# A change to a kernel

A Trainium2 kernel in Tile. Each change is traced through the code before it is run; then its result is given, and at the end why.

## The inputs

From the reference program:

~~~python
D_MODEL = 1024
BATCH = 1
SEQ = 1024
DEPTH = 1
DEC_BATCH = 8
DEC_SEQ = 1
PAST_LEN = 8192
PAGE_SIZE = 128
EXPAND = 2
D_MIX = EXPAND * D_MODEL
W_A = D_MIX // 2
W_B = D_MIX - W_A
CONV_WIDTH = 31
B_HEADS = 8
B_HEAD_DIM = W_B // B_HEADS
CHUNK = 128
D_IN = 3 * W_A + 3 * W_B
EPS = 1e-6
kernel_name = "hybrid_conv_chunkgmlp_decode_step"
_first_inputs = setup_inputs
_narrow_inputs = setup_inputs
~~~

The reference program's inputs, by name, type and shape:

~~~text
x_prompt: float32 [1, 1024, 1024]
x_sample: float32 [8, 1, 1024]
state_conv: float32 [1, 8, 30, 1024]
norm_g: float32 [1, 1024]
w_in: float32 [1, 1024, 6144]
conv_w: float32 [1, 31, 1024]
conv_b: float32 [1, 1024]
a_ln_g: float32 [1, 1024]
a_ln_b: float32 [1, 1024]
b_ln_g: float32 [1, 1024]
b_ln_b: float32 [1, 1024]
w_s: float32 [1, 8, 128, 128]
b_s: float32 [1, 8, 128]
w_out: float32 [1, 2048, 1024]
final_g: float32 [1024]
~~~

## The kernel

This version passes the check below.

~~~python
from collections import deque
from contextlib import ExitStack
import concourse.bass as bass
import concourse.tile as tile
from concourse import mybir
from concourse._compat import with_exitstack
from concourse.masks import make_identity
F32 = mybir.dt.float32
F32R = mybir.dt.float32r
AF = mybir.ActivationFunctionType
ALU = mybir.AluOpType
D = 1024
NP_ = 1024
NS = 8
NT = NP_ + NS
KT = 8
NG = 3
GW = NT // NG
WD = (128, 128, GW - 256)
CW = 31
H = CW - 1
EPS = 1e-6
WARM = 11
LAG = 2
PEWAIT = 2.5
UB = 4256
@with_exitstack
def body(ctx, tc, x_p, x_s, xT, w_in, w_out, state, stateT, conv_w, vecs, wsT, w00, b_s,
         yT, csT, cs_s, cv_p, cv_s):
    nc = tc.nc
    cpool = ctx.enter_context(tc.tile_pool(name="cpool", bufs=1))
    pool = ctx.enter_context(tc.tile_pool(name="pool", bufs=1))
    psp = ctx.enter_context(tc.tile_pool(name="psp", bufs=8, space=bass.MemoryType.PSUM))
    def U(shape, name, dt=F32):
        return pool.tile(shape, dt, tag="u", name=name, bufs=16)
    def BIG(shape, name, dt=F32):
        return pool.tile(shape, dt, tag="big", name=name, bufs=9)
    def HW(name):
        return pool.tile([128, KT, 2, GW], F32R, tag="hw", name=name, bufs=3)
    def MS(name):
        return psp.tile([128, 512], F32, tag="bank", name=name)
    def ZP(name):
        return [MS(f"{name}_{g}") for g in range(NG)]
    def C(shape, name, dt=F32):
        return cpool.tile(shape, dt, name=name)
    V = nc.vector
    A = nc.scalar
    T = nc.tensor
    G = nc.gpsimd
    ident = C([128, 128], "ident")
    make_identity(nc, ident)
    ones_m = C([128, 128], "ones_m")
    G.memset(ones_m, 1.0 / D)
    nhalf = C([128, 16], "nhalf")
    G.memset(nhalf, -0.5)
    vec = C([128, 7, 8], "vec")
    cw = C([128, 8, CW], "cw")
    w00t = C([8, 8], "w00t")
    dW = C([8, 8, 8], "dW")
    csmp = C([128, 8, 8], "csmp")
    small = C([128, 40], "small")
    st6 = C([128, 8, 4, 6], "st6")
    st6s = C([8, 2, 6], "st6s")
    mv = C([128, 9, 2], "mv")
    rs = C([128, 3, 9], "rs")
    CB, AG, AB, BG, BB, NGC, FG = range(7)
    est = {"pe": 0.0, "dve": 0.0}
    def dve(c):
        est["dve"] = max(est["dve"], est["pe"]) + c
    fill = deque()
    def pump(margin=1.0):
        while fill and est["dve"] < est["pe"] + margin:
            kind, cost, fn = fill[0]
            if kind == "pe" and margin < 1e8 and est["pe"] < est["dve"] + PEWAIT:
                return
            fill.popleft()
            fn()
            if kind == "pe":
                est["pe"] += cost
            else:
                dve(cost)
    steps = []
    a_k = [("gl", "val")]
    def pair(k):
        steps.extend([("gl", k), ("val", k)])
    def bpair(h):
        steps.extend([("bg", h), ("bu", h)])
    pair(0)
    for q in range(4):
        steps.extend([("v", 2 * q), ("v", 2 * q + 1)])
        pair(q + 1)
    bpair(0); pair(5); bpair(1); pair(6); bpair(2); pair(7)
    for h in range(3, 8):
        bpair(h)
    steps.extend(("ag", k) for k in range(8))
    N_IN = len(steps)
    steps.extend(("o", (g, half, nt)) for g in range(NG) for half in (1, 0) for nt in range(8))
    base = {"val": 0, "gl": 8, "ag": 16, "bu": 24, "v": 32, "bg": 40}
    NST = len(steps)
    wr, wh, wl = {}, {}, {}
    def load_w(s):
        if s < NST:
            kind, k = steps[s]
            wr[s] = U([128, KT * 128], f"wr{s}")
            src = w_out[k[1], k[2]] if kind == "o" else w_in[base[kind] + k]
            nc.sync.dma_start(wr[s], src.rearrange("p k n -> p (k n)"))
    def split_w(s):
        if s < NST:
            r = wr.pop(s)
            wh[s] = U([128, KT * 128], f"wh{s}", F32R)
            A.activation(wh[s], r, AF.Copy)
            wl[s] = U([128, KT * 128], f"wl{s}", F32R)
            V.tensor_tensor(out=wl[s], in0=r, in1=wh[s], op=ALU.subtract)
            dve(1.15)
    hx = [HW(f"hx{g}") for g in range(NG)]
    xt = {}
    def load_x(i):
        g, c = divmod(i, 3)
        n = WD[c]
        r = g * GW + 128 * c
        xt[i] = U([n, D], f"x{i}")
        if i < 8:
            nc.sync.dma_start(xt[i], x_p[r:r + n, :])
        else:
            nc.sync.dma_start(xt[i][:n - NS, :], x_p[r:, :])
            nc.sync.dma_start(xt[i][n - NS:, :], x_s)
    def rstd_x(i):
        n = WD[i % 3]
        junk = U([n, D], f"xj{i}") if i < 3 else xjunk[:n]
        A.activation(junk, xt[i], AF.Square, accum_out=small[:n, i:i + 1])
        V.tensor_scalar(out=small[:n, 10 + i:11 + i], in0=small[:n, i:i + 1], scalar1=1.0 / D,
                        scalar2=EPS, op0=ALU.mult, op1=ALU.add)
        G.tensor_tensor(out=small[:n, 20 + i:21 + i], in0=small[:n, 10 + i:11 + i],
                        in1=nhalf[:n, :1], op=ALU.pow)
        return small[:n, 20 + i:21 + i]
    xg = {}
    def load_xg(g, q):
        n = 3 if q < 2 else 2
        xg[g, q] = U([128, 3, GW], f"xg{g}_{q}")
        nc.sync.dma_start(xg[g, q][:, :n, :],
                          xT[384 * q:384 * q + 128 * n, g * GW:(g + 1) * GW].rearrange("(t p) s -> p t s", p=128))
    xr = {}
    def bcast_x(g):
        p = MS(f"xr{g}")
        for c, n in enumerate(WD):
            i = 3 * g + c
            T.matmul(p[:, 128 * c:128 * c + n], lhsT=small[:n, 20 + i:21 + i].to_broadcast([n, 128]),
                     rhs=ident[:n, :n], start=True, stop=True)
            xt.pop(i)
        xr[g] = p[:, :GW]
    def prep_x(g, q):
        n = 3 if q < 2 else 2
        t = xg.pop((g, q))
        for k in range(n):
            V.scalar_tensor_tensor(out=t[:, k, :], in0=t[:, k, :], scalar=vec[:, NGC, 3 * q + k:3 * q + k + 1],
                                   in1=xr[g], op0=ALU.mult, op1=ALU.mult)
        xg[g, q] = t
        A.activation(hx[g][:, 3 * q:3 * q + n, 0, :], t[:, :n, :], AF.Copy)
    def low_x(g, q):
        n = 3 if q < 2 else 2
        t = xg.pop((g, q))
        hv = hx[g][:, 3 * q:3 * q + n, 0, :]
        V.tensor_tensor(out=hx[g][:, 3 * q:3 * q + n, 1, :], in0=t[:, :n, :], in1=hv, op=ALU.subtract)
    zp = {}
    def mm(s, kts, groups, out=None):
        for kt in kts:
            cs = slice(kt * 128, kt * 128 + 128)
            for (w, e, first, last) in ((wh[s], 0, kt == 0, False), (wh[s], 1, False, False),
                                        (wl[s], 0, False, kt == KT - 1)):
                for g in groups:
                    T.matmul(zp[s][g][:, :GW], lhsT=w[:, cs], rhs=hx[g][:, kt, e, :],
                             start=first, stop=last)
                    est["pe"] += 0.1434
    def done_mm(s):
        wh.pop(s)
        wl.pop(s)
    sig, apad, cc, bg_t, t2, sgt = {}, {}, {}, {}, {}, {}
    vn = {}
    mixb = {}
    vs_ = {}
    Ssum = [None]
    def get_c(k):
        if k // 2 not in cc:
            cc[k // 2] = BIG([128, 2, NT], f"c{k // 2}")
        return cc[k // 2][:, k % 2, :]
    def conv_items(k):
        ap = apad[k]
        st = {}
        def start():
            c = get_c(k)
            st["c"] = c
            st["b"] = U([128, NP_], f"accb{k}")
            A.activation(c[:, :NP_], ap[:, 0:NP_], AF.Identity, scale=cw[:, k, 0:1],
                         bias=vec[:, CB, k:k + 1])
            A.activation(st["b"], ap[:, 1:1 + NP_], AF.Copy, scale=cw[:, k, 1:2])
            V.scalar_tensor_tensor(out=c[:, NP_:], in0=ap[:, H + NP_:H + NT], scalar=cw[:, k, H:CW],
                                   in1=csmp[:, k, :], op0=ALU.mult, op1=ALU.add)
        fill.append(("dve", 0.1, start))
        def tap(j):
            def f():
                o = st["c"][:, :NP_] if j % 2 == 0 else st["b"]
                V.scalar_tensor_tensor(out=o, in0=ap[:, j:j + NP_], scalar=cw[:, k, j:j + 1],
                                       in1=o, op0=ALU.mult, op1=ALU.add)
            return f
        for j in range(2, CW):
            fill.append(("dve", 1.2, tap(j)))
        def fin():
            c = st["c"]
            V.tensor_tensor(out=c[:, :NP_], in0=c[:, :NP_], in1=st["b"], op=ALU.add)
            apad.pop(k)
        fill.append(("dve", 1.15, fin))
        def acc():
            if k == 0:
                return
            if k == 1:
                Ssum[0] = U([128, NT], "ssum")
                V.tensor_tensor(out=Ssum[0], in0=get_c(0), in1=get_c(1), op=ALU.add)
            else:
                V.tensor_tensor(out=Ssum[0], in0=Ssum[0], in1=get_c(k), op=ALU.add)
        fill.append(("dve", 1.15 if k else 0.0, acc))
    ln = {}
    def ln_items():
        def mean():
            ln["m"] = U([128, NT], "lnmean")
            for g in range(NG):
                p = MS(f"lnm{g}")
                T.matmul(p[:, :GW], lhsT=ones_m, rhs=Ssum[0][:, g * GW:(g + 1) * GW], start=True, stop=True)
                A.activation(ln["m"][:, g * GW:(g + 1) * GW], p[:, :GW], AF.Copy)
            ln["q"] = U([128, NT], "lnq")
        fill.append(("pe", 1.8, mean))
        def cen(k):
            def f():
                c = get_c(k)
                V.tensor_tensor(out=c, in0=c, in1=ln["m"], op=ALU.subtract)
                if k == 0:
                    A.activation(ln["q"], c, AF.Square)
                else:
                    ln["s", k] = U([128, NT], f"lns{k}")
                    A.activation(ln["s", k], c, AF.Square)
            return f
        def qacc(k):
            def f():
                V.tensor_tensor(out=ln["q"], in0=ln["q"], in1=ln.pop(("s", k)), op=ALU.add)
            return f
        for k in range(8):
            fill.append(("dve", 1.15, cen(k)))
            if k >= 2:
                fill.append(("dve", 1.15, qacc(k - 1)))
        fill.append(("dve", 1.15, qacc(7)))
        def var():
            p = MS("lnv")
            for c in range(9):
                n = 128 if c < 8 else NS
                T.matmul(p[:n, c:c + 1], lhsT=ln["q"][:, 128 * c:128 * c + n], rhs=ones_m[:, :1],
                         start=True, stop=True)
            V.tensor_scalar(out=rs[:, 0, :8], in0=p[:, :8], scalar1=EPS, scalar2=None, op0=ALU.add)
            V.tensor_scalar(out=rs[:NS, 0, 8:9], in0=p[:NS, 8:9], scalar1=EPS, scalar2=None, op0=ALU.add)
            G.tensor_tensor(out=rs[:, 1, :8], in0=rs[:, 0, :8], in1=nhalf[:, :8], op=ALU.pow)
            G.tensor_tensor(out=rs[:NS, 1, 8:9], in0=rs[:NS, 0, 8:9], in1=nhalf[:NS, :1], op=ALU.pow)
            est["dve"] = max(est["dve"], est["pe"]) + 4.0
        fill.append(("pe", 2.0, var))
        def bc():
            ln["r"] = U([128, NT], "lnr")
            for q in range(3):
                p = MS(f"lnb{q}")
                w = 512 if q < 2 else NS
                for c in range(4 * q, min(4 * q + 4, 9)):
                    n = 128 if c < 8 else NS
                    o = 128 * (c - 4 * q)
                    T.matmul(p[:, o:o + n], lhsT=rs[:n, 1, c:c + 1].to_broadcast([n, 128]),
                             rhs=ident[:n, :n], start=True, stop=True)
                A.activation(ln["r"][:, 512 * q:512 * q + w], p[:, :w], AF.Copy)
            est["dve"] = max(est["dve"], est["pe"]) + 2.5
        fill.append(("pe", 2.0, bc))
        def nrm(k):
            def f():
                c = get_c(k)
                V.tensor_tensor(out=c, in0=c, in1=ln["r"], op=ALU.mult)
                A.activation(c, c, AF.Silu, scale=vec[:, AG, k:k + 1], bias=vec[:, AB, k:k + 1])
                ln["a", k] = True
            return f
        for k in range(8):
            fill.append(("dve", 1.15, nrm(k)))
    def v_transposes(k, vt):
        j, e = divmod(k, 2)
        if k == 0:
            vs_["t"] = U([NS, D], "vsm")
        vsm = vs_["t"]
        if e == 0:
            vn[j] = BIG([128, 8, 256], f"vn{j}")
        def part(q):
            def f():
                p = MS(f"vp{k}_{q}")
                if q < 2:
                    pv = p.rearrange("p (c d) -> p c d", c=4)
                    for c in range(4):
                        t0 = 128 * (4 * q + c)
                        T.transpose(pv[:, c, :], vt[:, t0:t0 + 128], ident)
                    A.activation(vn[j][:, 4 * q:4 * q + 4, 128 * e:128 * e + 128], pv, AF.Copy)
                else:
                    T.transpose(p[:NS, :128], vt[:, NP_:], ident)
                    A.activation(vsm[:, 128 * k:128 * k + 128], p[:NS, :128], AF.Copy)
                est["pe"] += 0.44
            return f
        return [part(0), part(1), part(2)]
    def v_stats(j):
        nc.sync.dma_start(cv_p[:, 256 * j:256 * j + 256], vn[j][:, 7, :])
        for c in range(8):
            V.bn_stats(st6[:, c, j, :], vn[j][:, c, :])
        dve(8 * 0.35)
    def v_aggr():
        nc.sync.dma_start(cv_s, vs_["t"])
        for c in range(8):
            V.bn_aggr(mv[:, c, :], st6[:, c, :, :])
        for q in range(2):
            V.bn_stats(st6s[:, q, :], vs_["t"][:, 512 * q:512 * q + 512])
        V.bn_aggr(mv[:NS, 8, :], st6s)
        dve(4.0)
        for (n, a, b) in ((128, 0, 8), (NS, 8, 9)):
            V.tensor_scalar(out=rs[:n, 0, a:b], in0=mv[:n, a:b, 1], scalar1=EPS, scalar2=None, op0=ALU.add)
            G.tensor_tensor(out=rs[:n, 1, a:b], in0=rs[:n, 0, a:b], in1=nhalf[:n, :b - a], op=ALU.pow)
        for (n, a, b) in ((128, 0, 8), (NS, 8, 9)):
            V.scalar_tensor_tensor(out=rs[:n, 2, a:b], in0=mv[:n, a:b, 0], scalar=-1.0, in1=rs[:n, 1, a:b],
                                   op0=ALU.mult, op1=ALU.mult)
    def v_norm(j, queue):
        def one(c):
            return lambda: A.activation(vn[j][:, c, :], vn[j][:, c, :], AF.Identity, scale=rs[:, 1, c:c + 1],
                                        bias=rs[:, 2, c:c + 1])
        queue.extend(one(c) for c in range(8))
        if j == 0:
            queue.append(lambda: A.activation(vs_["t"], vs_["t"], AF.Identity, scale=rs[:NS, 1, 8:9], bias=rs[:NS, 2, 8:9]))
    def gate_head(h):
        j, e = divmod(h, 2)
        t = U([128, NT], f"t2_{h}")
        t2[h] = t
        def part(q):
            def f():
                p = MS(f"gp{h}_{q}")
                if q < 2:
                    pv = p.rearrange("p (c d) -> p c d", c=4)
                    for c in range(4):
                        T.matmul(pv[:, c, :], lhsT=vn[j][:, 4 * q + c, 128 * e:128 * e + 128],
                                 rhs=wst[:, h, :], start=True, stop=True)
                    V.scalar_tensor_tensor(
                        out=t[:, 512 * q:512 * q + 512].rearrange("p (c d) -> p c d", c=4), in0=pv,
                        scalar=vec[:, BG, h:h + 1], in1=cg[:, h:h + 1, :].to_broadcast([128, 4, 128]),
                        op0=ALU.mult, op1=ALU.add)
                    dve(0.65)
                    est["pe"] += 0.87
                else:
                    T.matmul(p[:, :NS], lhsT=vs_["t"][:, 128 * h:128 * h + 128], rhs=dW[:, h, :],
                             start=True, stop=True)
                    V.scalar_tensor_tensor(
                        out=t[:, NP_:], in0=p[:, :NS], scalar=vec[:, BG, h:h + 1],
                        in1=cg[:, h, 0:1].to_broadcast([128, NS]), op0=ALU.mult, op1=ALU.add)
                    dve(0.15)
                    est["pe"] += 0.22
            return f
        return [part(0), part(1), part(2)]
    def evac(s):
        kind, k = steps[s]
        z = [b[:, :GW] for b in zp.pop(s)]
        def act(t, func):
            for g in range(NG):
                A.activation(t[:, g * GW:(g + 1) * GW], z[g], func)
        def mul(out, t):
            for g in range(NG):
                V.tensor_tensor(out=out[:, g * GW:(g + 1) * GW], in0=z[g], in1=t[:, g * GW:(g + 1) * GW], op=ALU.mult)
            dve(1.3)
        if kind == "gl":
            sig[k] = U([128, NT], f"sig{k}")
            act(sig[k], AF.Sigmoid)
            return []
        if kind == "val":
            ap = U([128, H + NT], f"apad{k}")
            apad[k] = ap
            V.memset(ap[:, :H], 0.0)
            mul(ap[:, H:], sig.pop(k))
            conv_items(k)
            if k == 7:
                ln_items()
            nc.sync.dma_start(csT[128 * k:128 * k + 128, :], ap[:, NP_:])
            return []
        if kind == "v":
            vt = U([128, NT], f"vt{k}")
            act(vt, AF.Copy)
            out = v_transposes(k, vt)
            if k % 2:
                out.append(lambda: v_stats(k // 2))
            if k == 7:
                out.append(v_aggr)
            return out
        if kind == "bg":
            bg_t[k] = U([128, NT], f"sgb{k}")
            act(bg_t[k], AF.Silu)
            return gate_head(k)
        if kind == "bu":
            g = bg_t.pop(k)
            mul(g, g)
            if k % 2 == 0:
                mixb[k // 2] = BIG([128, 2, NT], f"mb{k // 2}")
            V.tensor_tensor(out=mixb[k // 2][:, k % 2, :], in0=g, in1=t2.pop(k), op=ALU.mult)
            dve(1.15)
            return []
        if kind == "ag":
            sgt[k] = U([128, NT], f"sga{k}")
            act(sgt[k], AF.Silu)
            def fin():
                c = get_c(k)
                V.tensor_tensor(out=c, in0=c, in1=sgt.pop(k), op=ALU.mult)
            fill.append(("dve", 1.15, fin))
            return []
    m_ = {}
    yt = {}
    osq = {}
    po = {}
    def mixsrc(half, kt):
        return (mixb if half else cc)[kt // 2][:, kt % 2, :]
    def prep_m(g, half, kt):
        if kt == 0:
            m_[g, half] = HW(f"m{g}_{half}")
        m = m_[g, half]
        src = mixsrc(half, kt)[:, g * GW:(g + 1) * GW]
        A.activation(m[:, kt, 0, :], src, AF.Copy)
        V.tensor_tensor(out=m[:, kt, 1, :], in0=src, in1=m[:, kt, 0, :], op=ALU.subtract)
        dve(0.45)
    def mmo(s, kts):
        _, (g, half, nt) = steps[s]
        m = m_[g, half]
        z = po[g, nt]
        for kt in kts:
            cs = slice(kt * 128, kt * 128 + 128)
            for (w, e) in ((wh[s], 0), (wh[s], 1), (wl[s], 0)):
                T.matmul(z, lhsT=w[:, cs], rhs=m[:, kt, e, :], start=(half == 1 and kt == 0 and e == 0 and w is wh[s]),
                         stop=(half == 0 and kt == KT - 1 and w is wl[s]))
                est["pe"] += 0.1434
    def load_xr(g):
        for q in range(3):
            n = 3 if q < 2 else 2
            yt[g, q] = U([128, 3, GW], f"yt{g}_{q}")
            nc.sync.dma_start(yt[g, q][:, :n, :],
                              xT[384 * q:384 * q + 128 * n, g * GW:(g + 1) * GW].rearrange("(t p) s -> p t s", p=128))
    def evac_o(g, nt):
        y = yt[g, nt // 3][:, nt % 3, :]
        V.tensor_tensor(out=y, in0=po.pop((g, nt)), in1=y, op=ALU.add)
        if nt == 0:
            osq[g] = U([128, 3, GW], f"osq{g}")
        q = osq[g]
        A.activation(q[:, nt if nt < 2 else 2 - nt % 2, :], y, AF.Square)
        if 0 < nt < 7:
            V.tensor_tensor(out=q[:, 0, :], in0=q[:, 0, :], in1=q[:, 2 - nt % 2, :], op=ALU.add)
        dve(0.9)
    CH = ((0, 128), (128, 128), (256, GW - 256))
    def stat_o(g):
        p = MS(f"ov{g}")
        for c, (o, n) in enumerate(CH):
            for e in range(2):
                T.matmul(p[:n, c:c + 1], lhsT=osq[g][:, e, o:o + n], rhs=ones_m[:, :1], start=e == 0, stop=e == 1)
        V.tensor_scalar(out=rs[:, 0, 0:2], in0=p[:, 0:2], scalar1=EPS, scalar2=None, op0=ALU.add)
        V.tensor_scalar(out=rs[:CH[2][1], 0, 2:3], in0=p[:CH[2][1], 2:3], scalar1=EPS, scalar2=None, op0=ALU.add)
        G.tensor_tensor(out=rs[:, 1, 0:3], in0=rs[:, 0, 0:3], in1=nhalf[:, :3], op=ALU.pow)
    def bcast_o(g):
        p = MS(f"ob{g}")
        for c, (o, n) in enumerate(CH):
            T.matmul(p[:, o:o + n], lhsT=rs[:n, 1, c:c + 1].to_broadcast([n, 128]), rhs=ident[:n, :n],
                     start=True, stop=True)
        po[g, "r"] = p[:, :GW]
    def norm_o(g, nts):
        for nt in nts:
            y = yt[g, nt // 3][:, nt % 3, :]
            V.scalar_tensor_tensor(out=y, in0=y, scalar=vec[:, FG, nt:nt + 1], in1=po[g, "r"], op0=ALU.mult,
                                   op1=ALU.mult)
            def put(nt=nt, y=y):
                nc.sync.dma_start(yT[128 * nt:128 * nt + 128, g * GW:(g + 1) * GW], y)
            if g < 2:
                outq.append(put)
            else:
                put()
            dve(0.5)
    outq = deque()
    with tc.manual_schedule():
        load_x(0)
        load_x(1)
        load_x(2)
        load_w(0)
        nc.sync.dma_start(vec, vecs)
        load_x(3)
        load_x(4)
        load_x(5)
        load_w(1)
        load_xg(1, 0)
        load_xg(1, 1)
        load_xg(1, 2)
        warm = MS("warm")
        for _ in range(WARM):
            T.matmul(warm[:, :128], lhsT=ones_m, rhs=ident, start=True, stop=True)
        xjunk = U([128, D], "xjunk")
        dg = U([128, 3, 128], "dg")
        for i in range(3):
            r = rstd_x(i)
            n = WD[i]
            V.tensor_scalar(out=dg[:n, i, :n], in0=ident[:n, :n], scalar1=r, scalar2=None, op0=ALU.mult)
        split_w(0)
        def t0(kt):
            p = MS(f"xd{kt}")
            for i in range(3):
                n = WD[i]
                T.matmul(p[:, 128 * i:128 * i + n], lhsT=xt[i][:, 128 * kt:128 * kt + 128], rhs=dg[:n, i, :n],
                         start=True, stop=True)
            est["pe"] += 0.65
            A.activation(hx[0][:, kt, 0, :], p[:, :GW], AF.Copy, scale=vec[:, NGC, kt:kt + 1])
            V.scalar_tensor_tensor(out=hx[0][:, kt, 1, :], in0=p[:, :GW], scalar=vec[:, NGC, kt:kt + 1],
                                   in1=hx[0][:, kt, 0, :], op0=ALU.mult, op1=ALU.subtract)
        zp[0] = ZP("zp0")
        extra = {2: [lambda: rstd_x(3)], 3: [lambda: rstd_x(4)], 4: [lambda: rstd_x(5)], 5: [lambda: split_w(1)]}
        for kt in range(8):
            t0(kt)
            if kt >= LAG:
                mm(0, [kt - LAG], [0])
            for f in extra.get(kt, ()):
                f()
        for i in range(6, 9):
            load_x(i)
        for q in range(3):
            load_xg(2, q)
        load_w(2)
        nc.sync.dma_start(cw, conv_w)
        bcast_x(1)
        mm(0, range(8 - LAG, 8), [0])
        prep_x(1, 0)
        zp[1] = ZP("zp1")
        prep_x(1, 1)
        rstd_x(6)
        low_x(1, 0)
        mm(1, range(0, 8), [0])
        prep_x(1, 2)
        rstd_x(7)
        low_x(1, 1)
        mm(0, range(0, 3), [1])
        rstd_x(8)
        low_x(1, 2)
        mm(0, range(3, 6), [1])
        bcast_x(2)
        mm(0, range(6, 8), [1])
        prep_x(2, 0)
        prep_x(2, 1)
        low_x(2, 0)
        mm(1, range(0, 8), [1])
        prep_x(2, 2)
        low_x(2, 1)
        low_x(2, 2)
        mm(0, range(0, 8), [2])
        load_w(3)
        split_w(2)
        evac(0)
        done_mm(0)
        wst = U([128, 8, 128], "wst")
        nc.sync.dma_start(wst, wsT)
        nc.sync.dma_start(w00t, w00.to_broadcast([8, 8]))
        bsb = U([128, 8, 128], "bsb")
        nc.sync.dma_start(bsb, b_s.to_broadcast([128, 8, 128]))
        stt = BIG([128, 8, 8, H], "stt")
        nc.sync.dma_start(stt, stateT)
        mm(1, range(0, 8), [2])
        G.affine_select(out=wst, in_=wst, pattern=[[0, 8], [1, 128]], compare_op=ALU.is_ge, fill=0.0,
                        base=0, channel_multiplier=-1)
        V.tensor_tensor(out=stt, in0=stt, in1=cw[:, :, None, :H].to_broadcast([128, 8, 8, H]), op=ALU.mult)
        V.tensor_reduce(out=csmp, in_=stt, axis=mybir.AxisListType.X, op=ALU.add)
        V.tensor_tensor(out=csmp, in0=csmp, in1=vec[:, CB, :, None].to_broadcast([128, 8, 8]), op=ALU.add)
        V.tensor_tensor(out=dW, in0=ident[:8, None, :8].to_broadcast([8, 8, 8]),
                        in1=w00t[:, :, None].to_broadcast([8, 8, 8]), op=ALU.mult)
        dve(5.0)
        nc.sync.dma_start(cs_s, state[:, 1:, :])
        cg = U([128, 8, 128], "cg")
        def make_c():
            for q in range(2):
                p = MS(f"rsum{q}")
                T.matmul(p, lhsT=ones_m, rhs=wst[:, 4 * q:4 * q + 4, :], start=True, stop=True)
                est["pe"] += 0.86
                for e in range(4):
                    h = 4 * q + e
                    V.tensor_scalar(out=cg[:, h, :], in0=p[:, 128 * e:128 * e + 128],
                                    scalar1=vec[:, BB, h:h + 1], scalar2=float(D), op0=ALU.mult, op1=ALU.mult)
            V.tensor_tensor(out=cg, in0=cg, in1=bsb, op=ALU.add)
            dve(3.0)
        afill = deque()
        for s in range(2, N_IN):
            zp[s] = ZP(f"zp{s}")
            last = s == N_IN - 1
            if not last:
                mm(s, [0], range(NG))
            else:
                mm(s, range(0, 4), [0])
            work = list(evac(s - 1))
            done_mm(s - 1)
            if s == 2:
                work.append(make_c)
            load_w(s + 2)
            split_w(s + 1)
            if last:
                load_w(s + 3)
                split_w(s + 2)
            pump()
            if last:
                mm(s, range(4, 8), [0])
                for kt in range(8):
                    prep_m(0, 1, kt)
                for g in (1, 2):
                    mm(s, range(0, 4), [g])
                    pump()
                    mm(s, range(4, 8), [g])
                    pump()
                continue
            mm(s, [1], range(NG))
            pump()
            mm(s, [2], range(NG))
            pump()
            for i, kt in enumerate(range(3, 8)):
                if i < len(work):
                    work[i]()
                for _ in range(2):
                    if afill:
                        afill.popleft()()
                pump()
                mm(s, [kt], range(NG))
                pump()
            if steps[s] == ("gl", 4):
                for j in range(4):
                    v_norm(j, afill)
        evac(N_IN - 1)
        done_mm(N_IN - 1)
        for kt in range(8):
            fill.append(("dve", 0.0, lambda kt=kt: prep_m(0, 0, kt)))
        pend = None
        for s in range(N_IN, NST):
            _, (g, half, nt) = steps[s]
            if half == 1:
                po[g, nt] = MS(f"po{g}_{nt}")[:, :GW]
            mmo(s, range(0, 2))
            if s > N_IN:
                done_mm(s - 1)
            if pend:
                evac_o(*pend)
                pend = None
            load_w(s + 3)
            split_w(s + 2)
            if half == 0 and nt == 0:
                load_xr(g)
            for _ in range(2):
                if outq:
                    outq.popleft()()
            if half == 0 and nt == 0:
                m_.pop((g, 1))
            mmo(s, range(2, 5))
            pump(8.0)
            if half == 1:
                if g > 0 and nt == 1:
                    stat_o(g - 1)
                if g > 0 and nt == 2:
                    bcast_o(g - 1)
                if g > 0 and 3 <= nt < 7:
                    norm_o(g - 1, (2 * nt - 6, 2 * nt - 5))
                if g > 0:
                    prep_m(g, 0, nt)
                elif nt == 7:
                    pump(1e9)
            elif g < 2:
                prep_m(g + 1, 1, nt)
            mmo(s, range(5, 8))
            pump(8.0)
            if half == 0:
                pend = (g, nt)
        evac_o(*pend)
        stat_o(2)
        bcast_o(2)
        norm_o(2, range(8))
_INS = ["x_p", "x_s", "xT", "w_in", "w_out", "state", "stateT", "conv_w", "vecs", "wsT", "w00", "b_s"]
_OUTS = [("yT", (1024, 1032)), ("csT", (1024, 38)), ("cs_s", (8, 29, 1024)), ("cv_p", (128, 1024)),
         ("cv_s", (8, 1024))]
def kernel(x_prompt, x_sample, state_conv, norm_g, w_in, conv_w, conv_b, a_ln_g, a_ln_b, b_ln_g, b_ln_b,
           w_s, b_s, w_out, final_g):
    import numpy as np
    import concourse.bacc as bacc
    from concourse.bass_utils import run_bass_kernel_spmd
    def col(v):
        return np.asarray(v).reshape(8, 128).T
    xp = np.asarray(x_prompt)[0]
    xs = np.asarray(x_sample)[:, 0, :]
    st = np.asarray(state_conv)[0]
    ws = np.asarray(w_s)[0]
    arr = {
        "x_p": xp,
        "x_s": xs,
        "xT": np.concatenate([xp, xs], axis=0).T,
        "w_in": np.asarray(w_in)[0].reshape(8, 128, 48, 128).transpose(2, 1, 0, 3),
        "w_out": np.asarray(w_out)[0].reshape(2, 8, 128, 8, 128).transpose(0, 3, 2, 1, 4),
        "state": st,
        "stateT": st.transpose(2, 0, 1).reshape(8, 128, 8, 30).transpose(1, 0, 2, 3),
        "conv_w": np.asarray(conv_w)[0].T.reshape(8, 128, 31).transpose(1, 0, 2),
        "vecs": np.stack([col(v) for v in (conv_b, a_ln_g, a_ln_b, b_ln_g, b_ln_b, norm_g, final_g)], axis=1),
        "wsT": ws.transpose(2, 0, 1),
        "w00": ws[:, 0, 0].reshape(1, 8),
        "b_s": np.asarray(b_s).reshape(1, 8, 128),
    }
    arr = {k: np.ascontiguousarray(v) for k, v in arr.items()}
    nc = bacc.Bacc("TRN2", target_bir_lowering=False, num_devices=1)
    args = [nc.dram_tensor(n, arr[n].shape, mybir.dt.from_np(arr[n].dtype), kind="ExternalInput").ap() for n in _INS]
    args += [nc.dram_tensor(n, s, F32, kind="ExternalOutput").ap() for n, s in _OUTS]
    with tile.TileContext(nc) as tc:
        body(tc, *args)
    r = run_bass_kernel_spmd(nc, [arr], core_ids=[0]).results[0]
    y = np.ascontiguousarray(r["yT"].T)
    cs = np.ascontiguousarray(r["csT"].T)
    return (y[:1024].reshape(1, 1024, 1024), y[1024:].reshape(8, 1, 1024),
            cs[:30].reshape(1, 1, 30, 1024), np.concatenate([r["cs_s"], cs[30:, None]], axis=1)[None],
            r["cv_p"].reshape(1, 1, 128, 1024), r["cv_s"].reshape(1, 8, 1, 1024))
~~~

## The check

Each version is built for the chip and then run in the instruction-level simulator with its race detector on. The run must end, and the outputs must be finite and agree with the reference within bounds. A version can fail by a data race, a semaphore race, a deadlock, NaN or inf, wrong values, a read of memory that it has not written, or a refusal by the build. The simulator fills memory that was never written with NaN and refuses most reads of bytes that still belong to an earlier tile. Tile gives a tile its slot at its first write; tiles of one tag take their slots in the order in which the code first writes them, while other ready work may be reordered; a deadlock over slots is found when the kernel is built.

## Change 1, to the kernel above

~~~diff
--- before.py
+++ after.py
@@ -118,7 +118,7 @@
         g, c = divmod(i, 3)
         n = WD[c]
         r = g * GW + 128 * c
-        xt[i] = U([n, D], f"x{i}")
+        xt[i] = (U if i < 6 else BIG)([n, D], f"x{i}")
         if i < 8:
             nc.sync.dma_start(xt[i], x_p[r:r + n, :])
         else:
@@ -128,15 +128,15 @@
         n = WD[i % 3]
         junk = U([n, D], f"xj{i}") if i < 3 else xjunk[:n]
         A.activation(junk, xt[i], AF.Square, accum_out=small[:n, i:i + 1])
-        V.tensor_scalar(out=small[:n, 10 + i:11 + i], in0=small[:n, i:i + 1], scalar1=1.0 / D,
-                        scalar2=EPS, op0=ALU.mult, op1=ALU.add)
+        (V if i < 6 else G).tensor_scalar(out=small[:n, 10 + i:11 + i], in0=small[:n, i:i + 1], scalar1=1.0 / D,
+                                          scalar2=EPS, op0=ALU.mult, op1=ALU.add)
         G.tensor_tensor(out=small[:n, 20 + i:21 + i], in0=small[:n, 10 + i:11 + i],
                         in1=nhalf[:n, :1], op=ALU.pow)
         return small[:n, 20 + i:21 + i]
     xg = {}
     def load_xg(g, q):
         n = 3 if q < 2 else 2
-        xg[g, q] = U([128, 3, GW], f"xg{g}_{q}")
+        xg[g, q] = BIG([128, 3, GW], f"xg{g}_{q}")
         nc.sync.dma_start(xg[g, q][:, :n, :],
                           xT[384 * q:384 * q + 128 * n, g * GW:(g + 1) * GW].rearrange("(t p) s -> p t s", p=128))
     xr = {}
@@ -488,9 +488,9 @@
         load_x(4)
         load_x(5)
         load_w(1)
-        load_xg(1, 0)
-        load_xg(1, 1)
-        load_xg(1, 2)
+        for q in range(3):
+            load_xg(1, q)
+            load_x(6 + q)
         warm = MS("warm")
         for _ in range(WARM):
             T.matmul(warm[:, :128], lhsT=ones_m, rhs=ident, start=True, stop=True)
@@ -519,25 +519,23 @@
                 mm(0, [kt - LAG], [0])
             for f in extra.get(kt, ()):
                 f()
-        for i in range(6, 9):
-            load_x(i)
         for q in range(3):
             load_xg(2, q)
         load_w(2)
         nc.sync.dma_start(cw, conv_w)
         bcast_x(1)
         mm(0, range(8 - LAG, 8), [0])
+        rstd_x(6)
         prep_x(1, 0)
         zp[1] = ZP("zp1")
+        rstd_x(7)
         prep_x(1, 1)
-        rstd_x(6)
         low_x(1, 0)
         mm(1, range(0, 8), [0])
+        rstd_x(8)
         prep_x(1, 2)
-        rstd_x(7)
         low_x(1, 1)
         mm(0, range(0, 3), [1])
-        rstd_x(8)
         low_x(1, 2)
         mm(0, range(3, 6), [1])
         bcast_x(2)
~~~

### Trace

1. The diff in order.
 - `load_x`: x6, x7, x8 move from tag "u" (16 slots) to tag "big" (9 slots).
 - `rstd_x`: for i = 6, 7, 8 the mult/add on `small` moves from VectorE to GpSimd.
 - `load_xg`: all six xg tiles (g = 1, 2; q = 0..2) move from "u" to "big".
 - Prologue: the xg1 loads now alternate with the x6..x8 loads on the sync queue.
 - After the t0 loop: the old loop that loaded x6..x8 is removed.
 - `rstd_x(6)`, `rstd_x(7)`, `rstd_x(8)` each move a few lines earlier.

2. Slot size of "big". Older tiles: vn is 8·256·4 = 8192 B, c and mb are 2·1032·4 = 8256 B, stt is 8·8·30·4 = 7680 B. The new ones: x is 1024·4 = 4096 B, xg is 3·344·4 = 4128 B. The largest stays 8256 B. In "u" the largest is apad, (30+1032)·4 = 4248 B, and it is untouched. Neither pool grows, so no space sum is needed.

3. Can "big" run out of slots in the prologue? First writes in code order: xg1_0, x6, xg1_1, x7, xg1_2, x8 take six. `load_xg(2, q)` for q = 0..2 takes three more. That is exactly nine, so no DMA on the sync queue waits for a slot up to here. The tenth is stt, whose DMA is written after `mm(0, range(0, 8), [2])`.

4. Does stt wait on something written later than itself? Last readers: x6 in the Square of `rstd_x(6)`, x7 and x8 likewise, xg1_0 in `low_x(1, 0)`, xg1_1 in `low_x(1, 1)`, xg1_2 in `low_x(1, 2)`, xg2_q in `low_x(2, q)`. All are written before stt. `xt.pop(i)` in `bcast_x` only drops a dictionary entry; its matmul reads `small` and `ident`. None of the nine has a reader after stt, so whichever slot stt takes is released by earlier work. The wait has no cycle.

5. Steady state of "big". After stt come c0 (conv start from the evacuation of val 0), vn0, vn1 and so on. The peak before any mixb tile is at most stt + 4 vn + 4 c = 9, but stt is last read by the `tensor_reduce` before the main loop. By mb0 at ("bu", 0) the set is at most 4 vn + 4 c + mb0 = 9. mb1 comes at ("bu", 2), after heads 0 and 1 have finished vn0. No prologue tile lives that far, so the change adds nothing to this peak.

6. Tag "u". Before the t0 loop it now has x0..x5, wr0, wr1 = 8, then xj0..xj2, dg, wh0, wl0, with wr0 dead after its split; xjunk comes at kt = 2. That is 15 at once at the most, counting the dead ones; wh1 and wl1 come at kt = 5, when wr0, xj0..xj2 have no readers left. The next "u" load is wr2, after the loop, when x0..x2 and dg are finished too. Removing nine tiles from this tag only lowers the demand. xjunk is still first written at `rstd_x(3)`, before `rstd_x(6)`.

7. Does the loading order on sync block anything? The x6..x8 DMAs now sit before the xg2 loads and `load_w(2)`. All take free slots. The sync queue issues them without depending on a compute result. wr2 is first read in `split_w(2)`, far later.

8. Who writes x6..x8 before `rstd_x`? `load_x(6 + q)` in the prologue. For i = 8, g = 2, c = 2: n = 344 − 256 = 88, r = 688 + 256 = 944, `x_p[944:]` has 80 rows and `x_s` 8 rows, covering partitions 0..87. The Square reads exactly [88, 1024]. For i = 6 and 7: r = 688 and 816, n = 128, last row 943, inside x_p. With the old loop removed, each is loaded once and none is missing. Fully covered.

9. The xg tiles: q = 2 writes only two of three t-blocks, and `prep_x` and `low_x` use `[:, :n, :]` with n = 2. The unwritten third block is not read. The rows for q = 2 are 768..1023, within xT.

10. The GpSimd `tensor_scalar`. Operands are `small[:n, i]` and `small[:n, 10 + i]`, both SBUF fp32, with immediates 1/1024 and 1e-6. The Trainium skill forbids GpSimd PSUM operands, and there are none here. Is the input ready? ScalarE's `accum_out` writes column i, and Tile orders this cross-engine read after it. The next instruction on GpSimd is the pow reading column 10 + i. The skill's GPSIMD reference warns that consecutive Pool instructions are no barrier between cores; here each core reads only partitions that it wrote itself, and Tile tracks the dependence in any case. The arithmetic is the same mult then add, in fp32.

11. Does moving `rstd_x(6)` before `prep_x(1, 0)` disturb `small`? `bcast_x(1)` reads columns 23, 24, 25. `rstd_x(6..8)` writes columns 6..8, 16..18, 26..28. Byte-disjoint. `bcast_x(2)` reads 26, 27, 28 and comes after `mm(0, range(3, 6), [1])`, past all three calls. The columns do not alias: 10 + 8 = 18 < 20, and 28 < 40.

12. xjunk is written by the Squares for i = 3..8, all on ScalarE, with no reader; repeated writes to one tile by one engine are tracked by Tile. ScalarE now meets the Square of x6 before the Copy of `prep_x(1, 0)`; the Square needs only x6's DMA, which has no compute input. No cycle with VectorE or TensorE.

13. PSUM: no `MS` call moves relative to another, and no matmul moves. `zp[1] = ZP("zp1")` still precedes `mm(1, ...)`, its first write. Bank use order is unchanged.

14. Python scope: the prologue's new `for q in range(3)` binds q in `body`. The nested functions that use q take it as a parameter or bind it themselves, and no lambda in `extra` uses it. `(U if i < 6 else BIG)(...)` calls the chosen helper, both with signature (shape, name, dt).

15. Weighing. The riskiest new access is the tenth "big" first write, stt, over a slot used by x or xg tiles. It is closed by the last `low_x(2, 2)` and by `rstd_x(8)` both preceding `stt = BIG(...)`. The GpSimd `tensor_scalar` is the only new operand form and stays in SBUF with fp32. No fault was found, so the forecast is a pass.

Verdict before the run: it passes the check (chance of passing: 92 in 100).

### Result

The version passed the check.

## Why change 1 passed

A near version deadlocked:

~~~text
DeadlockException: Deadlock detected!
Tile wl0_149 (needed by I-150, InstTensorTensor from kernel.py::113) is waiting for a slot of tag 'u' of pool 'pool' (bufs=16); all of that tag's slots are held by dg_131, wh0_147, wr0_94, wr1_103, x0_88, x1_90, x2_92, x3_97, x4_99, x5_101, x6_107, x7_111, x8_115, xg1_0_105, xg1_1_109, xg1_2_113.
If the tiles on a line above must be live at the same time, raise bufs= for their tag or give some of them another tag.
  line 707, in kernel: with tile.TileContext(nc) as tc:
~~~

From that version to this one:

~~~diff
--- before.py
+++ after.py
@@ -119,5 +119,5 @@
         n = WD[c]
         r = g * GW + 128 * c
-        xt[i] = U([n, D], f"x{i}")
+        xt[i] = (U if i < 6 else BIG)([n, D], f"x{i}")
         if i < 8:
             nc.sync.dma_start(xt[i], x_p[r:r + n, :])
@@ -137,5 +137,5 @@
     def load_xg(g, q):
         n = 3 if q < 2 else 2
-        xg[g, q] = U([128, 3, GW], f"xg{g}_{q}")
+        xg[g, q] = BIG([128, 3, GW], f"xg{g}_{q}")
         nc.sync.dma_start(xg[g, q][:, :n, :],
                           xT[384 * q:384 * q + 128 * n, g * GW:(g + 1) * GW].rearrange("(t p) s -> p t s", p=128))
~~~

The riskiest point is the early hoist of x6, x7 and x8. They are now loaded before `split_w(0)`, while their first readers, `rstd_x(6)` to `rstd_x(8)`, are written after the `t0` loop.

In the near version these three and xg1_0 to xg1_2 all took tag "u". With x0 to x5, wr0, wr1, dg and wh0 they filled its 16 slots, so `wl[s] = U(...)` for wl0 found none. The message lists exactly those holders. None could be freed: wr0 is read by the instruction that writes wl0, and the others have readers written later, which `tc.manual_schedule()` and the order within the tag keep behind it. The deciding rules are in the stated check and in `tc.manual_schedule()`: a tile takes its slot at first write, in code order within a tag, and each engine issues its instructions in the order written.

The passing lines are `(U if i < 6 else BIG)` and `xg[g, q] = BIG(...)`. At wl0 "u" then holds at most x0 to x5, wr0, wr1, dg and wh0, ten tiles, plus any xj tile not yet released (three at most). In "big" the hoisted x6 to x8, xg1_0 to xg1_2 and the three xg2 tiles make nine, exactly its `bufs=9`. The tenth, stt, is first written after `low_x(2, 2)` and `rstd_x(8)`, so its slot comes from finished work.

The parent kernel was protected by loading x6 to x8 only after the loop: thirteen holders at wl0, not sixteen.

The trace in hindsight. The forecast was right. Steps 3, 4 and 6 decided it: nine first writes fill "big" exactly, stt follows every last reader, and "u" reaches 15 up to xjunk with dead tiles counted, before wh1 and wl1, whose first writes come when wr0 and xj0 to xj2 have no readers left. Recounted: x0 to x5, wr0 and wr1 give 8; xj0 to xj2, dg, wh0, wl0 and xjunk give 15. The "big" sizes of step 2 and the row counts of step 8 also hold. Step 7 says too much of wr2: 17 tiles of "u" are first written before it on 16 slots, so at least one slot has been reused and the DMA of wr2 may wait for compute to release one. That is harmless, since enough earlier tiles have all their readers written before it. The simulator pass agrees with steps 10 to 12 on the GpSimd operands, the `small` columns and xjunk; a run on the chip is not run.

To carry over. When loads are hoisted above other first writes of the same tag, count the tiles held at each later first write, and check that the tag they are moved to also has enough slots until their last readers.
